# A change to a kernel

A Trainium2 kernel in raw Bass. Each change is traced through the code before it is run; then its result is given, and at the end why.

## The inputs

From the reference program:

~~~python
D_MODEL = 2048
BATCH = 1
SEQ = 512
DEPTH = 1
CHUNK = 64
D_RWKV = D_MODEL // 2
D_HGRN = D_MODEL - D_RWKV
RWKV_HEAD = 64
RWKV_HEADS = D_RWKV // RWKV_HEAD
DECAY_RANK = max(32, int(round(1.8 * D_RWKV ** 0.5 / 32)) * 32)
A_RANK = max(32, int(round(1.8 * D_RWKV ** 0.5 / 32)) * 32)
VRES_RANK = max(32, int(round(1.3 * D_RWKV ** 0.5 / 32)) * 32)
HGRN_EXPAND = 128
HGRN_HEADS = D_HGRN // HGRN_EXPAND
HGRN_HEAD_V = D_HGRN // HGRN_HEADS
RWKV_COLS = 4 * D_RWKV + DECAY_RANK + A_RANK
HGRN_COLS = 4 * D_HGRN
IN_COLS = RWKV_COLS + HGRN_COLS
ALPHA = (2 * DEPTH) ** 0.25
BETA = (8 * DEPTH) ** -0.25
LN_EPS = 1e-5
GN_EPS = 64e-5
RMS_EPS = 1e-5
LB_FLOOR = 1e-30
DEPTH_2 = 2
Q_BLOCK = 128
N_MIXERS = 2
EPS = 1e-6
A_HEADS = 16
A_NOPE = 128
A_ROPE = 64
A_QK = A_NOPE + A_ROPE
A_V = 128
A_Q_LORA = 512
A_KV_LORA = 512
A_WIDTH = A_HEADS * A_V
A_IN = A_Q_LORA + A_KV_LORA + A_ROPE + A_WIDTH
ROPE_THETA = 10000.0
B_HEADS = 8
B_HD = 128
B_V = 2 * B_HD
def setup_inputs(seed=0):
    out = dict(first_inputs(seed))
    for name, value in second_inputs(seed + 1).items():
        if name != "x":
            out[name + "_2"] = value
    return out
def setup_inputs(seed=0):
    import zlib
    import numpy as np
    out = dict(_drawn_inputs(seed))
    spreads = {}
    factors = {'w_decay_up': 8.0,
     'a0': 5.928,
     'k_k': 8.0,
     'k_a': 5.586,
     'ln_x_w': 5.898,
     'ln_x_b': 8.0,
     'g_norm_w': 4.612,
     'a_norm_2': 8.0,
     'a_q_norm_2': 8.0,
     'a_kv_norm_2': 8.0,
     'a_q_gain_2': 8.0,
     'a_k_gain_2': 8.0,
     'b_norm_2': 3.537,
     'b_q_gain_2': 6.818,
     'b_k_gain_2': 6.805,
     'b_lambda_q2_2': 11.087,
     'b_subln_2': 62.168,
     'b_lambda_k1_2': 4.473}
    for name, (base, spread) in spreads.items():
        noise = np.random.default_rng([zlib.crc32(name.encode()), seed]).standard_normal(out[name].shape)
        drawn = base * np.exp(spread * noise) if base else spread * noise
        out[name] = __import__('jax').numpy.asarray(drawn.astype(out[name].dtype))
    for name, factor in factors.items():
        out[name] = (out[name] * factor).astype(out[name].dtype)
    return out
~~~

## The kernel

This version passes the check below. Parts that the changes do not touch are left out, as marked.

~~~python
from contextlib import ExitStack
import numpy as np
import concourse.bass as bass
from concourse import mybir
ACT = mybir.ActivationFunctionType
ALU = mybir.AluOpType
AX = mybir.AxisListType
F32 = mybir.dt.float32
F32R = mybir.dt.float32r
I32 = mybir.dt.int32
P = 128
SEQ = 512
D_MODEL = 2048
KB = D_MODEL // P
TB = SEQ // P
# ... lines 16 to 18 left out
PAIRS = D_RWKV // P
# ... lines 20 to 22 left out
A_HEADS, A_NOPE, A_ROPE, A_LORA = 16, 128, 64, 512
# ... lines 24 to 65 left out
H_LEVELS = (64, 32, 16, 8, 4, 2, 1)
def constants():
    i = np.arange(P)
    ident = np.eye(P)
    blocks = (i[:, None] // 64 == i[None, :] // 64)
# ... lines 71 to 78 left out
    row = np.arange(7)[None, :] == 3 + 0 * i[:, None]
    halves = np.arange(4)[None, :] == i[:, None] // 64
    common = np.concatenate([ident, np.ones((P, P)), blocks, rot, inv_freq[i % 32][:, None],
                             np.tile(-slopes, (P, 1)), row, halves], 1)
    s, t = i[:, None] % 64, np.arange(64)[None, :]
    rwkv = [s < t, s <= t, (t % 2 == 1) & (s == t - 1), s == t]
    for m in LEVELS:
        rwkv.append((s // (2 * m) == t // (2 * m)) & ((s // m) % 2 == 1) & ((t // m) % 2 == 0))
# ... lines 87 to 96 stand in the diff
C_IDENT, C_ONES, C_BLOCKS, C_ROT, C_FREQ, C_SLOPE = 0, P, 2 * P, 3 * P, 4 * P, 4 * P + 1
C_ROW = C_SLOPE + B_HEADS
C_HALVES = C_ROW + 7
C_END = C_HALVES + 4
# ... lines 101 to 108 stand in the diff
        self.sem, self.order, self.at = sem, names.split(), 0
        self.n = len(self.order)
        assert len(set(self.order)) == self.n
    def done(self, name, turn=0):
        return turn * self.n + (self.order.index(name) + 2)
    def mark(self, name):
        assert self.order[self.at % self.n] == name, (self.order[self.at % self.n], name)
        self.at += 1
# ... lines 117 to 121 left out
    def after(self, turns=1):
        return turns * self.n + 1
T_LORA = 0
T_RWKV = T_LORA + 1
T_HGRN = T_RWKV + 4 * PAIRS
T_OUT1 = T_HGRN + 4 * H_HEADS
# ... lines 128 to 137 left out
    def take(self, name, cols, dtype=F32):
        t = self.nc.alloc_sbuf_tensor_at(name, [P, cols], dtype, offset=self.at)
        self.at += -(-4 * cols // 32) * 32
        assert self.at <= self.end, (name, self.at - self.end)
        return t
    def over(self, name, other_start, cols, dtype=F32):
        return self.nc.alloc_sbuf_tensor_at(name, [P, cols], dtype, offset=other_start)
def tokens(ap, width):
    return ap.rearrange("p (c t) -> p c t", t=width)
def spread(ap, n, width):
    return ap.unsqueeze(2).to_broadcast([ap.shape[0], n, width])
def repeat(ap, n):
    return ap.unsqueeze(1).to_broadcast([ap.shape[0], n, ap.shape[1]])
def halves(ap, m):
    v = ap.rearrange("p (x h m) -> p x h m", h=2, m=m)
    return v[:, :, 0, :], v[:, :, 1, :]
def build(nc, io):
    stack = ExitStack()
    with stack:
        sem = lambda name: stack.enter_context(nc.semaphore(name))
        steps_of = {"pe": [], "act": [], "dve": []}
        def steps(name, names):
            steps_of[name.split("_")[-1]].append(sem(name))
            return Steps(steps_of[name.split("_")[-1]][-1], names)
# ... lines 162 to 164 left out
        proj = [stack.enter_context(nc.psum_tensor(f"proj{b}", [P, 512], F32)) for b in range(4)]
        work = [stack.enter_context(nc.psum_tensor(f"work{b}", [P, 512], F32)) for b in range(4)]
# ... lines 167 to 183 left out
        ident = common[:, C_IDENT:C_IDENT + P]
# ... lines 185 to 189 left out
        xh, xl = ([tokens(x_parts[b // UNIT_KB][part][:, :], SEQ)[:, b % UNIT_KB] for b in range(KB)]
                  for part in range(2))
        mix_v = tokens(mix[:, :], SEQ)
# ... lines 193 to 205 left out
        tile_free = sem("tile_free")
# ... lines 207 to 220 left out
        def load_unit(sp, unit, slot, parts):
            sp.wait_ge(w_used, unit + 1)
            for dst, src in parts:
                sp.dma_start(dst, src).then_inc(w_loaded[slot], 16)
# ... lines 225 to 233 left out
        def split_weights(pool):
            def split(s, unit, turn, pieces=PIECES):
# ... lines 236 to 241 left out
                for q in range(pieces):
                    pool.wait_ge(hi_done, PIECES * unit + q + 1)
                    pool.tensor_tensor(part(lo_v, s, q), part(raw_v, s, q), part(hi_v, s, q).bitcast(F32),
                                       ALU.subtract).then_inc(w_split, 1)
# ... lines 246 to 263 left out
        def project(pe, unit, tile, bank, slot=0):
# ... lines 265 to 307 left out
        def load_constants(sp):
            def load(dst, src):
                sp.dma_start(dst, src).then_inc(consts_loaded, 16)
# ... lines 311 to 324 left out
        def start_pe(pe):
# ... lines 326 to 341 left out
            pe.transpose(work[0][:, 0:N1], rows1[0:N1, :], ident[0:N1, 0:N1]).then_inc(S1_PE.mark("par1"), 1)
            pe.transpose(work[1][:, 0:N2], rows2[0:N2, :], ident[0:N2, 0:N2]).then_inc(S1_PE.mark("par2"), 1)
            run(part)
            stage_end(pe, 1, [(S1_PE.sem, S1_PE.after())])
        def start_act(act):
            for n in range(KB):
                act.wait_ge(S1_PE.sem, S1_PE.done(f"x{n}"))
                act.activation(x_blocks(0, n), tokens(work[n % 4][:, :], P), ACT.Copy).then_inc(S1_ACT.mark(f"hi{n}"), 1)
            act.wait_ge(S1_PE.sem, S1_PE.done("par1"))
            act.activation(par1[:, 0:N1], work[0][:, 0:N1], ACT.Copy).then_inc(S1_ACT.mark("par1"), 1)
            act.wait_ge(S1_PE.sem, S1_PE.done("par2"))
            act.activation(par2[:, 0:N2], work[1][:, 0:N2], ACT.Copy).then_inc(S1_ACT.mark("par2"), 1)
            act.wait_ge(S1_ACT.sem, S1_ACT.done("par1"))
            act.activation(half1[:, 0:N1], par1[:, 0:N1], ACT.Copy, scale=0.5).then_inc(S1_ACT.mark("half1"), 1)
            act.wait_ge(S1_DVE.sem, S1_DVE.done("lb_d"))
            act.activation(lbt[:, 16:24], lbt[:, 8:16], ACT.Exp).then_inc(S1_ACT.mark("e_lb"), 1)
            act.wait_ge(S1_DVE.sem, S1_DVE.done("lb_rest"))
            act.activation(lbt[:, 56:64], lbt[:, 40:48], ACT.Ln, scale=2.0 ** 60).then_inc(S1_ACT.mark("l_floor"), 1)
            act.activation(lbs[:, 8:16], lbt[:, 48:56], ACT.Ln).then_inc(S1_ACT.mark("l_rest"), 1)
            stage_end(act, 1, [(S1_ACT.sem, S1_ACT.after())])
        def start_dve(dve):
            for n in range(KB):
                dve.wait_ge(S1_ACT.sem, S1_ACT.done(f"hi{n}"))
                dve.tensor_tensor(x_blocks(1, n), tokens(work[n % 4][:, :], P), x_blocks(0, n).bitcast(F32),
                                  ALU.subtract).then_inc(S1_DVE.mark(f"lo{n}"), 1)
# ... lines 367 to 371 left out
            dve.tensor_tensor(lbt[:, 8:16], logits, lbt[:, 0:8], ALU.subtract).then_inc(S1_DVE.mark("lb_d"), 1)
# ... lines 373 to 377 left out
            dve.tensor_tensor(lbt[:, 0:8], lbt[:, 32:40], lbt[:, 32:40], ALU.subtract).then_inc(S1_DVE.mark("lb"), 1)
# ... lines 379 to 386 left out
            dve.tensor_tensor(lbs[:, 16:24], lbs[:, 8:16], lbs[:, 0:8], ALU.subtract).then_inc(S1_DVE.mark("l_diff"), 1)
            stage_end(dve, 1, [(S1_DVE.sem, S1_DVE.after())])
        RSQRT = "half_bits guess rx rh rw rv ry sx sh out_"
        def rsqrt_steps(dve, steps, turn, scratch, y, w, out, tag=""):
            n = out.shape[1]
            x, h = (scratch[:, k * n:(k + 1) * n] for k in range(2))
            done = lambda ins, name: ins.then_inc(steps.mark(tag + name), 1)
# ... lines 394 to 468 left out
        HEADS = (slice(0, 64), slice(64, 128))
# ... lines 470 to 502 left out
        def rwkv_prep_pe(pe, p):
# ... lines 504 to 513 left out
            mm.then_inc(PR_PE.mark("ss"), 1)
# ... lines 515 to 521 left out
            mm.then_inc(PR_PE.mark("inv"), 1)
        def rwkv_within_pe(pe, p):
# ... lines 524 to 545 left out
            for m in LEVELS:
# ... lines 547 to 555 left out
                for c in range(NC_R):
                    for hs in HEADS:
                        _, odd = halves(tri_t[hs, c64(c)], m)
# ... lines 559 to 603 left out
        def rwkv_act(act):
            act.wait_ge(LORA_DVE.sem, LORA_DVE.done("zero_y"))
            tile_done(act, U_LORA + 1)
            act.activation(yt(0), proj[3][:, :], ACT.Copy).then_inc(tile_free, 1)
            act.wait_ge(LORA_DVE.sem, LORA_DVE.done("s"))
            act.activation(wa[0:RANK, :], wa[0:RANK, :], ACT.Tanh).then_inc(lora_tanh, 1)
            def take_tiles(p, tiles):
                for j in tiles:
                    tile_done(act, U_RWKV + 8 * p + 2 * j + 1)
                    act.activation(yt(j), proj[j][:, :], ACT.Copy).then_inc(tile_free, 1)
# ... lines 614 to 626 left out
        def rwkv_prep_act(act, p):
            need = lambda steps, name: act.wait_ge(steps.sem, steps.done(name, p))
            act.activation(lora_s[:, :], lora[:, bass.ds(p * P, P)], ACT.Copy).then_inc(PR_ACT.mark("lora"), 1)
            need(PR_PE, "lin")
            act.activation(a_gate, work[1][:, :], ACT.Tanh, bias=h1("a0", p), scale=0.5).then_inc(PR_ACT.mark("ta"), 1)
            act.activation(log_w, work[2][:, :], ACT.Tanh, bias=h1("w0", p), scale=0.5).then_inc(PR_ACT.mark("tw"), 1)
# ... lines 633 to 637 left out
            act.activation(e_inc, log_l, ACT.Exp).then_inc(PR_ACT.mark("einc"), 1)
            act.activation(e_neg, log_l, ACT.Exp, scale=-1.0).then_inc(PR_ACT.mark("eneg"), 1)
            yield
            need(PR_DVE, "Lx")
            act.activation(e_exc, e_exc, ACT.Exp).then_inc(PR_ACT.mark("eexc"), 1)
        def turn_heads(act, dst, bank):
            for q in range(2):
                for h in range(2):
                    ins = act.activation(dst.rearrange("p (b q d) -> p b q d", q=2, d=64)[HEADS[h], :, q],
# ... lines 647 to 649 left out
        def rwkv_within_act(act, p):
            need = lambda steps, name: act.wait_ge(steps.sem, steps.done(name, p))
            for name, dst, bank in (("Bs", b_t[:, :], 0), ("Vs", v_t[:, :], 3), ("Ks", k_t[:, :], 1)):
                need(RW_PE, name)
                turn_heads(act, dst, bank).then_inc(RW_ACT.mark(name), 1)
            need(RW_DVE, "s_z")
            act.activation(gate, sh[:, Z_], ACT.Tanh, scale=0.5).then_inc(RW_ACT.mark("tz"), 1)
# ... lines 657 to 675 left out
        def rwkv_dve(dve):
            for j in range(4):
                ins = dve.memset(y[:, j * Y0:j * Y0 + 1], 0.0)
            ins.then_inc(LORA_DVE.mark("zero_y"), 1)
            dve.wait_ge(tile_free, T_LORA + 1)
            dve.wait_ge(LORA_DVE.sem, LORA_DVE.done("zero_y"))
            dve.tensor_tensor(diff, y_prev(0), yt(0), ALU.subtract).then_inc(LORA_DVE.mark("d"), 1)
# ... lines 683 to 693 left out
        def shift(dve, p, j, steps, name):
            dve.wait_ge(tile_free, T_RWKV + 4 * p + j + 1)
            dve.wait_ge(steps.sem, steps.so_far(p))
            dve.tensor_tensor(diff, y_prev(j), yt(j), ALU.subtract).then_inc(steps.mark("d_" + name), 1)
# ... lines 698 to 701 left out
        def rwkv_prep_dve(dve, p):
            need = lambda steps, name: dve.wait_ge(steps.sem, steps.done(name, p))
            chain = lambda: dve.wait_ge(PR_DVE.sem, PR_DVE.so_far(p))
            done = lambda ins, name: ins.then_inc(PR_DVE.mark(name), 1)
# ... lines 706 to 726 left out
            done(dve.tensor_tensor_scan(log_l, c_rwkv[:, CR_RESET:CR_RESET + SEQ], log_w, 0.0, ALU.mult, ALU.add), "L")
# ... lines 728 to 736 left out
            done(dve.tensor_scalar(work[1][:, 16:24], work[1][:, 0:8], 1e-24, None, ALU.max), "ss")
# ... lines 738 to 744 left out
            done(dve.tensor_tensor(k_s[:, :], k_mod, e_neg, ALU.mult), "K")
# ... lines 746 to 760 left out
            done(dve.tensor_tensor(ar[:, :, 1, :], tokens(sh[:, R_], 64), tokens(e_inc, 64), ALU.mult), "R")
            yield
            yield from shift(dve, p, V_, PR_DVE, "v")
        def rwkv_within_dve(dve, p):
            need = lambda steps, name: dve.wait_ge(steps.sem, steps.done(name, p))
            chain = lambda: dve.wait_ge(RW_DVE.sem, RW_DVE.so_far(p))
            done = lambda ins, name: ins.then_inc(RW_DVE.mark(name), 1)
# ... lines 768 to 787 left out
            for n, m in enumerate(LEVELS):
                need(RW_PE, f"Y{m}")
                chain()
                done(dve.tensor_tensor(tokens(y_m, 64), tokens(work[0][:, :], 64),
                                       repeat(c_rwkv[:, CR_LEVEL + 64 * n:CR_LEVEL + 64 * (n + 1)], NC_R), ALU.mult),
# ... lines 793 to 797 left out
                _, odd = halves(tri_t, m)
                chain()
                done(dve.tensor_tensor(odd, odd, work[2][:, 0:SEQ // 2].rearrange("p (x m) -> p x m", m=m),
# ... lines 801 to 804 left out
        def rwkv_chunks_dve(dve, p, prep):
            need = lambda steps, name: dve.wait_ge(steps.sem, steps.done(name, p))
            chain = lambda: dve.wait_ge(RW_DVE.sem, RW_DVE.so_far(p))
            done = lambda ins, name: ins.then_inc(RW_DVE.mark(name), 1)
            need(RW_ACT, "Ks")
            for c in range(NC_R):
# ... lines 811 to 822 left out
                new = slice(((c + 1) % 2) * 64, ((c + 1) % 2) * 64 + 64)
# ... lines 824 to 834 left out
            done(dve.tensor_reduce(small[:, 24:32], tokens(work[3][:, :], 64), AX.X, ALU.add), "gmean")
            chain()
            done(dve.scalar_tensor_tensor(tokens(g_cen, 64), spread(small[:, 24:32], NC_R, 64), -1.0 / 64,
                                          tokens(work[3][:, :], 64), ALU.mult, ALU.add), "gcen")
            need(RW_ACT, "gsq")
            done(dve.tensor_reduce(small[:, 24:32], tokens(g_sq, 64), AX.X, ALU.add), "gvar")
# ... lines 841 to 844 left out
            done(dve.tensor_tensor(tokens(g_cen, 64), tokens(g_cen, 64), spread(small[:, 32:40], NC_R, 64), ALU.mult),
# ... lines 846 to 859 left out
        def out_half(pe, st_, i, j, h):
# ... lines 861 to 865 left out
            for k in range(UNIT_KB):
                b = h * UNIT_KB + k
                pe.wait_ge(st_.lo.sem, st_.lo.done(f"lo{b}"))
                mm = multiply(pe, proj[j % 4][:, :], hi_v[:, s, k], lo_v[:, s, k],
# ... lines 870 to 887 left out
        def out_split_act(act, st_, blocks):
            for k in blocks:
                act.activation(st_.o_hi[k], st_.source[:, k], ACT.Copy).then_inc(st_.hi.mark(f"hi{k}"), 1)
        def out_split_dve(dve, st_, blocks):
            for k in blocks:
                dve.wait_ge(st_.hi.sem, st_.hi.done(f"hi{k}"))
                dve.tensor_tensor(st_.o_lo[k], st_.source[:, k], st_.o_hi[k].bitcast(F32),
                                  ALU.subtract).then_inc(st_.lo.mark(f"lo{k}"), 1)
        FIRST, LAST = range(UNIT_KB), range(UNIT_KB, KB)
        def flat(ap):
            return ap.rearrange("p a t -> p (a t)")
        o_hi4 = tokens(nc.alloc_sbuf_tensor_at("o_hi4", [P, KB * SEQ], F32R, offset=stage_start)[:, :], SEQ)
        o_lo4 = tokens(nc.alloc_sbuf_tensor_at("o_lo4", [P, KB * SEQ], F32R, offset=o_start)[:, :], SEQ)
# ... lines 901 to 908 stand in the diff
                hg_steps.append(f"D{H_LEVELS[n + 1]}")
            hg_steps.append(f"Q{m} K{m}")
# ... lines 911 to 917 stand in the diff
        hy = a3.take("hy", 4 * SEQ)
        hyt = tokens(hy[:, :], SEQ)
        sig = a3.take("sig", 2 * SEQ)
# ... lines 921 to 927 stand in the diff
        kd_t = a3.take("kd_tok", SEQ)
# ... lines 929 to 934 stand in the diff
                yield from project(pe, U_HGRN + 8 * h + 2 * j, T_HGRN + 4 * h + j, j, U_HGRN + 2 * j)
        def hgrn_pe(pe):
            part = hgrn_project(pe, 1)
            for parts in hgrn_mix_pe(pe, 0, 14):
                run(part, 2 * parts)
            run(part)
            with pe.Fori(2, H_HEADS) as i:
                part = hgrn_project(pe, i)
                for parts in hgrn_mix_pe(pe, i - 1):
                    run(part, 2 * parts)
                run(part)
            part = out_first_halves(pe, OUT1)
            for parts in hgrn_mix_pe(pe, H_HEADS - 1):
                run(part, 2 * parts)
            run(part)
# ... lines 950 to 959 stand in the diff
            for c in range(TB):
                cs = slice(c * P, (c + 1) * P)
                mm = pe.matmul(work[3][:, cs], ht[2][:, cs], sig[:, cs], start=True, stop=True)
            mm.then_inc(HG_PE.mark("diag"), 1)
# ... lines 964 to 978 stand in the diff
            mm.then_inc(HG_PE.mark("KV"), 1)
            yield 2
            need(HG_DVE, "a1")
            for c in range(TB):
                cs = slice(c * P, (c + 1) * P)
                if c:
                    need(HG_DVE, f"S{c}")
                    pe.matmul(work[0][:, cs], hst[:, (c % 2) * P:(c % 2) * P + P], ht[5][:, cs],
                              start=True, stop=False)
                pe.matmul(work[0][:, cs], i_t[:, cs], att[:, cs], start=(c == 0), stop=True)\
                  .then_inc(HG_PE.mark(f"O{c}"), 1)
            yield 1
            need(HG_ACT, "osq")
            for b in range(TB):
                mm = pe.matmul(work[2][:, b:b + 1], ht[8][:, b * P:(b + 1) * P], ones[:, 0:1], start=True, stop=True)
            mm.then_inc(HG_PE.mark("ss"), 1)
            yield 2
            need(HG_DVE, "out_")
            for b in range(TB):
                mm = pe.transpose(work[3][:, b * P:(b + 1) * P], h_small[:, 4 + b:5 + b].to_broadcast([P, P]), ident)
            mm.then_inc(HG_PE.mark("inv"), 1)
        def hgrn_act(act):
            act.preload_act_table_set("natural_log_exp_and_others")
            act.dma_start(c_hgrn[:, :], io["c_hgrn"]).then_inc(hgrn_consts, 16)
# ... lines 1003 to 1009 stand in the diff
                take_tiles(i)
            hgrn_mix_act(act, H_HEADS - 1)
            OUT1.hi.marked_in_loop(UNIT_KB)
            stage_end(act, 3, [(HG_ACT.sem, HG_ACT.after(H_HEADS))])
        def hgrn_mix_act(act, h):
            need = lambda steps, name: act.wait_ge(steps.sem, steps.done(name, h))
            chain = lambda: act.wait_ge(HG_ACT.sem, HG_ACT.so_far(h))
            step = lambda name, out, in_, func, **kw: act.activation(out, in_, func, **kw)\
                .then_inc(HG_ACT.mark(name), 1)
            t = [x[:, :] for x in ht]
            lb_col = lambda n: lbs[:, bass.ds(8 * n + h, 1)]
            act.activation(flat(o_hi4[:, bass.ds(h, 1), :]), flat(mix_v[:, bass.ds(h, 1), :]), ACT.Copy)\
               .then_inc(OUT1.hi.sem, 1)
            need(HG_DVE, "clip")
            step("e", sig[:, :], sig[:, :], ACT.Exp, scale=-1.0)
            chain()
            step("l", sig[:, :], sig[:, :], ACT.Ln, bias=1.0)
            chain()
            step("s", sig[:, :], sig[:, :], ACT.Exp, scale=-1.0)
            act.wait_ge(tile_free, T_HGRN + 4 * h + HF + 1)
            step("af", t[0], hyt[:, HF], ACT.Abs)
            chain()
# ... lines 1032 to 1037 stand in the diff
            chain()
            step("e2", t[3], t[3], ACT.Exp, scale=-1.0)
            chain()
            step("l2", t[3], t[3], ACT.Ln, bias=1.0)
            need(HG_DVE, "b")
            step("eb", t[6], t[4], ACT.Exp)
            need(HG_DVE, "dl")
# ... lines 1045 to 1064 stand in the diff
            OUT1.lo.marked_in_loop(UNIT_KB)
            stage_end(dve, 3, [(HG_DVE.sem, HG_DVE.after(H_HEADS))])
        def hgrn_mix_dve(dve, h):
            need = lambda steps, name: dve.wait_ge(steps.sem, steps.done(name, h))
            chain = lambda: dve.wait_ge(HG_DVE.sem, HG_DVE.so_far(h))
            done = lambda ins, name: ins.then_inc(HG_DVE.mark(name), 1)
            t = [x[:, :] for x in ht]
            lb_col = lambda n: lbs[:, bass.ds(8 * n + h, 1)]
            dve.wait_ge(tile_free, T_HGRN + 4 * h + 2)
            chain()
            done(dve.tensor_scalar(sig[:, :], hy[:, 0:2 * SEQ], -40.0, None, ALU.max), "clip")
            dve.wait_ge(OUT1.hi.sem, h + 2)
            part = lambda v: flat(v[:, bass.ds(h, 1), :])
            dve.tensor_tensor(part(o_lo4), part(mix_v), part(o_hi4).bitcast(F32), ALU.subtract).then_inc(OUT1.lo.sem, 1)
            need(HG_ACT, "s")
            done(dve.tensor_tensor(sig[:, :], sig[:, :], hy[:, 0:2 * SEQ], ALU.mult), "qz")
# ... lines 1081 to 1087 stand in the diff
            chain()
            done(dve.tensor_tensor(t[1], t[1], t[3], ALU.add), "lf")
            chain()
            done(dve.tensor_tensor_scan(t[4], c_hgrn[:, CH_RESET:CH_RESET + SEQ], t[1], 0.0, ALU.mult, ALU.add), "b")
            need(HG_ACT, "eb")
            done(dve.tensor_tensor(t[5], sig[:, 0:SEQ], t[6], ALU.mult), "qh")
# ... lines 1094 to 1114 stand in the diff
                done(dve.tensor_tensor(odd, odd, masked[:, :].rearrange("p (x m) -> p x m", m=m), ALU.add), f"a{m}")
            differences(0)
# ... lines 1117 to 1134 stand in the diff
            need(HG_PE, "KV")
            for c in range(1, TB):
                new = hst[:, (c % 2) * P:(c % 2) * P + P]
                kv = work[1][:, (c - 1) * P:c * P]
                if c == 1:
                    done(dve.tensor_copy(new, kv), "S1")
                else:
                    chain()
                    if c == 3:
                        need(HG_PE, "O1")
                    done(dve.scalar_tensor_tensor(new, hst[:, ((c - 1) % 2) * P:((c - 1) % 2) * P + P],
                                                  t[6][:, c * P - 1:c * P], kv, ALU.mult, ALU.add), f"S{c}")
            need(HG_PE, "ss")
            done(dve.tensor_scalar(work[2][:, 16:20], work[2][:, 0:4], 1.0 / P, RMS_EPS, ALU.mult, ALU.add), "ms")
            rsqrt(dve, HG_DVE, h, work[2][:, 16:24], h_small[:, 0:4], h_small[:, 8:12], h_small[:, 4:8])
            need(HG_PE, "inv")
# ... lines 1151 to 1154 left out
        def token_sums(pe, bank, block, column):
            for b in range(TB):
                mm = pe.matmul(bank[:, bass.ds(column(b), 1)], block[:, b * P:(b + 1) * P], ones[:, 0:1],
                               start=True, stop=True)
            return mm
        STRIP = 32
        def strip(bank, row):
            return bank[row * STRIP:(row + 1) * STRIP, :]
        def row_sums(pe, bank, row, block, left=None, first=True, last=True):
            left = ones[:, 0:STRIP] if left is None else left
            return pe.matmul(strip(bank, row), left, block, start=first, stop=last)
        def rows_by_token(pe, bank, rows):
            pe.sem_inc(pe_waited, 1)
            for b in range(TB):
                mm = pe.transpose(bank[:, b * P:(b + 1) * P], rows[:, b * P:(b + 1) * P], ident)
            return mm
        def rows_in(bank, x, n):
            return bank[:, :].rearrange("p (b r z) -> p r b z", r=4, z=STRIP)[:, x:x + n, :, 0]
        def token_values(pe, bank, values):
            for b in range(TB):
                mm = pe.transpose(bank[:, b * P:(b + 1) * P], values[:, b:b + 1].to_broadcast([P, P]), ident)
# ... lines 1176 to 1179 left out
        res = tokens(a4.take("alpha_x_plus_y", KB * SEQ)[:, :], SEQ)
# ... lines 1181 to 1219 left out
        def out1_dve(dve):
# ... lines 1221 to 1225 left out
            def add_tile(i, j):
# ... lines 1227 to 1230 left out
                dve.scalar_tensor_tensor(res[:, c], res[:, c], ALPHA, proj[j % 4][:, :],
# ... lines 1232 to 1239 left out
                dve.tensor_tensor(d4[:, :], res[:, c], work[1][:, :], ALU.subtract).then_inc(d_made, 1)
# ... lines 1241 to 1289 left out
        MLA_BANK = lambda j: (j + 1) % 4
# ... lines 1291 to 1339 left out
        def lat_act(act):
            pos = io["positions_2"]
            act.dma_start(pos_i[:, :], pos.to_broadcast([P, SEQ])).then_inc(pos_loaded, 16)
            act.dma_start(pos_col_i[:, :], pos.rearrange("a (b t) -> t (a b)", t=P), allow_slow_non_contiguous=True)\
               .then_inc(pos_loaded, 16)
            for k in range(KB):
# ... lines 1346 to 1348 left out
                act.activation(xh[k], mix_v[:, k], ACT.Copy, scale=p2("a_norm", k)).then_inc(LN_ACT.mark(f"hi{k}"), 1)
# ... lines 1350 to 1354 left out
            act.activation(r_all[:, :], work[1][:, :], ACT.Copy).then_inc(LN_ACT.mark("rinv"), 1)
            def gate_tanhs(i):
                for j in range(4):
                    act.wait_ge(tile_free, T_GATE + 4 * i + j + 1)
                    act.activation(g_tanh[j % 2][:, :], g_raw[j % 2][:, :], ACT.Tanh, scale=0.5).then_inc(gate_tanh, 1)
# ... lines 1360 to 1370 left out
            act.activation(ss_rope[:, :], work[0][:, 0:TB], ACT.Copy).then_inc(POS_ACT.mark("ssp"), 1)
# ... lines 1372 to 1383 left out
        def latent_high(act, blocks):
            for k in blocks:
                act.wait_ge(LN2_DVE.sem, LN2_DVE.done(f"n{k}"))
                act.activation(lat_hi[:, k], normed(k), ACT.Copy).then_inc(LN2_ACT.mark(f"hi{k}"), 1)
        def lat_dve(dve):
            chain = lambda: dve.wait_ge(LN_DVE.sem, LN_DVE.so_far())
            done = lambda ins, name: ins.then_inc(LN_DVE.mark(name), 1)
# ... lines 1391 to 1394 left out
            done(dve.tensor_tensor(n_small[:, 16:20], md, md, ALU.mult), "mm")
# ... lines 1396 to 1434 left out
            done = lambda ins, name: ins.then_inc(POS.mark(name), 1)
# ... lines 1436 to 1467 left out
            def scaled(dst, unit, bank):
                tile_done(dve, unit)
                dve.tensor_tensor(dst, bank[:, :], r_all[:, :], ALU.mult).then_inc(tile_free, 1)
# ... lines 1471 to 1522 left out
        def latent_norm(dve, x, name):
            chain = lambda: dve.wait_ge(LN2_DVE.sem, LN2_DVE.so_far())
            done = lambda ins, step: ins.then_inc(LN2_DVE.mark(step), 1)
# ... lines 1526 to 1542 left out
        def lat_weights(sp):
            gates_at = 2 * A_LORA + A_ROPE
            out_weights(sp, GATES, a_w_in[:, gates_at:gates_at + D_MODEL])
            for h in range(2):
                slot = (U_KPE + h) % SLOTS
                src = a_w_in[h * 1024:(h + 1) * 1024, 2 * A_LORA:2 * A_LORA + A_ROPE]\
# ... lines 1549 to 1662 left out
        def mla_scale_pe(pe, p, part):
# ... lines 1664 to 1690 left out
            for h in range(2):
                token_values(pe, work[2 + h], m_small[:, 8 + 4 * h:12 + 4 * h]).then_inc(MA_PE.mark(f"inv{h}"), 1)
# ... lines 1693 to 1737 left out
        def rope_square(act, p):
            tile_done(act, U_MLA + 4 * p + 1)
            act.activation(m_sq[2][:, :], proj[MLA_BANK(2)][:, :], ACT.Square).then_inc(MA_ACT.mark("sq2"), 1)
        def mla_heads_act(act, p, split=lambda blocks: None):
# ... lines 1742 to 1747 left out
            act.activation(m_e[0][:, :], work[2][:, :], ACT.Copy).then_inc(MA_ACT.mark("rows"), 1)
            split(range(3, 4))
            def take_values(h):
                act.wait_ge(tile_free, T_MLA + 7 * p + 5 + h)
                tile_done(act, U_MLA + 4 * p + UNIT_OF[5 + h])
                act.activation(m_vr[h][:, :], proj[MLA_BANK(5 + h)][:, :], ACT.Copy).then_inc(tile_free, 1)
            take_values(0)
            high = lambda out, x, name: act.activation(out, x, ACT.Copy).then_inc(MA_ACT.mark(name), 1)
# ... lines 1756 to 1760 left out
            for h in range(2):
                need(MA_PE, f"vt{h}")
                act.activation(m_vt[h][:, :], work[h][:, :], ACT.Copy).then_inc(MA_ACT.mark(f"vt{h}"), 1)
# ... lines 1764 to 1770 left out
            for k in pipe:
                if k < HB:
                    need(MA_DVE, f"nb{k}")
                    act.activation(m_e[k % 2][:, :], m_sc[k % 2][:, :], ACT.Exp, bias=m_row[:, 2 + k % 2:3 + k % 2],
                                   scale=m_small[:, k:k + 1], accum_out=m_row[:, 4 + k % 2:5 + k % 2])\
# ... lines 1776 to 1792 left out
        def take_tile(dve, p, j):
# ... lines 1794 to 1800 left out
            if j == 2:
                dve.wait_ge(MA_ACT.sem, MA_ACT.done("sq2", p))
                ins = dve.tensor_scalar(dst, proj[MLA_BANK(j)][:, :], p2("q_rope"), None, ALU.mult)
            else:
                ins = dve.tensor_copy(dst, proj[MLA_BANK(j)][:, :])
            ins.then_inc(tile_free, 1)
# ... lines 1807 to 1809 left out
        def mla_heads_dve(dve, p, take_next, split=lambda blocks: None):
            need = lambda steps, name: dve.wait_ge(steps.sem, steps.done(name, p))
            chain = lambda: dve.wait_ge(MA_DVE.sem, MA_DVE.so_far(p))
            done = lambda ins, name: ins.then_inc(MA_DVE.mark(name), 1)
# ... lines 1814 to 1891 left out
        def add_tile(dve, st_, i, j, group=None):
# ... lines 1893 to 1896 left out
            dve.tensor_tensor(out, h, proj[j % 4][:, :], ALU.add).then_inc(tile_free, 1)
# ... lines 1898 to 1929 left out
        def norm_b_high(act, blocks):
            for k in blocks:
                act.activation(xh[k], mix_v[:, k], ACT.Copy, scale=p2("b_norm", k)).then_inc(NB_ACT.mark(f"hi{k}"), 1)
        def norm_b_low(dve, blocks):
            for k in blocks:
                dve.wait_ge(NB_ACT.sem, NB_ACT.done(f"hi{k}"))
                dve.scalar_tensor_tensor(xl[k], mix_v[:, k], p2("b_norm", k), xh[k].bitcast(F32),
                                         ALU.mult, ALU.subtract).then_inc(NB_DVE.mark(f"lo{k}"), 1)
# ... lines 1938 to 2014 left out
        def diff_pe(pe):
# ... lines 2016 to 2026 left out
            pe.wait_ge(DP_DVE.sem, DP_DVE.done("l2"))
# ... lines 2028 to 2044 left out
        def diff_scale_pe(pe, p, part):
# ... lines 2046 to 2062 left out
            for c in range(2):
                token_values(pe, work[2 + c], d_small[:, 8 + 4 * c:12 + 4 * c]).then_inc(DI_PE.mark(f"inv{c}"), 1)
# ... lines 2065 to 2107 left out
        def diff_act(act):
            pos = io["positions_2"]
            act.dma_start(d_pos_i[:, :], pos.to_broadcast([P, SEQ])).then_inc(dpos_loaded, 16)
# ... lines 2111 to 2113 left out
            act.activation(d_r[:, :], work[1][:, :], ACT.Copy).then_inc(NB_ACT.mark("rinv"), 1)
# ... lines 2115 to 2118 left out
            act.activation(lam[:, 2:4], work[2][:, 0:2], ACT.Exp).then_inc(DP_ACT.mark("lexp"), 1)
# ... lines 2120 to 2127 left out
        def diff_heads_act(act, p, before_scores=lambda: None):
# ... lines 2129 to 2134 left out
            act.activation(d_vt[:, 0:SEQ], work[2][:, :], ACT.Copy).then_inc(DI_ACT.mark("rows"), 1)
# ... lines 2136 to 2139 left out
            for c in range(2):
                act.activation(dq_hi[c][:, :], d_q[c][:, :], ACT.Copy).then_inc(DI_ACT.mark(f"hq{c}"), 1)
            def gate_tanh_of(x):
                act.wait_ge(tile_free, T_DIFF + 8 * p + 7 + x)
                act.activation(d_gt[:, :], d_gr[:, :], ACT.Tanh, scale=0.5).then_inc(DI_ACT.mark(f"t{x}"), 1)
            gate_tanh_of(0)
            for c in range(2):
                need(DI_DVE, f"k{c}")
                act.activation(dk_hi[c][:, :], d_k[c][:, :], ACT.Copy).then_inc(DI_ACT.mark(f"hk{c}"), 1)
            before_scores()
            gate_tanh_of(1)
            for k in dpipe:
                if k < TB:
                    for c, x in enumerate("ab"):
# ... lines 2154 to 2156 left out
                        act.activation(d_e[c][:, :], d_sc[c][:, :], ACT.Exp, bias=d_row[:, 2 + c:3 + c],
                                       scale=d_small[:, 4 * c + k:4 * c + k + 1], accum_out=d_row[:, 4 + c:5 + c])\
                           .then_inc(DI_ACT.mark(f"e{x}{k}"), 1)
                if 1 <= k <= TB:
# ... lines 2161 to 2163 left out
                    act.activation(d_pt[:, :], work[2][:, :], ACT.Copy).then_inc(DI_ACT.mark(f"pT{k - 1}"), 1)
                if k >= 2:
                    need(DI_PE, f"V{k - 2}")
                    act.activation(tokens(d_v[:, :], SEQ)[:, :, (k - 2) * P:(k - 1) * P], tokens(work[3][:, 0:256], P),
                                   ACT.Copy).then_inc(DI_ACT.mark(f"o{k - 2}"), 1)
            act.wait_ge(DI_ACT.sem, DI_ACT.so_far(p))
            for x in range(2):
                act.activation(d_sq[x][:, :], d_v[:, x * SEQ:(x + 1) * SEQ], ACT.Square).then_inc(DI_ACT.mark(f"osq{x}"), 1)
        def diff_dve(dve):
# ... lines 2173 to 2175 left out
            done = lambda ins, name: ins.then_inc(DP_DVE.mark(name), 1)
# ... lines 2177 to 2210 left out
        def diff_heads_dve(dve, p, before_scores=lambda: None):
            need = lambda steps, name: dve.wait_ge(steps.sem, steps.done(name, p))
            chain = lambda: dve.wait_ge(DI_DVE.sem, DI_DVE.so_far(p))
            done = lambda ins, name: ins.then_inc(DI_DVE.mark(name), 1)
            gate = lambda x: flat(mix2_v[:, bass.ds(2 * p + x, 1), :])
            rs, nsl = d_small[:, 0:16], d_small[:, 48:56]
            def take(j, dst):
                chain()
                tile_done(dve, U_DIFF + 16 * p + 2 * j + 1)
                dve.tensor_tensor(dst, proj[j % 4][:, :], d_r[:, :], ALU.mult).then_inc(tile_free, 1)
# ... lines 2221 to 2313 left out
        def out3_act(act):
            out_split_act(act, OUT3, LAST)
            with act.Fori(0, KB // 4) as i:
                for b in range(TB):
                    act.wait_ge(OT_PE.sem, OT_PE.done(f"t{b}", i))
                    cols = bass.ds(4 * P * i, 4 * P)
                    act.activation(y_tok_v[:, b, cols], work[b][:, :], ACT.Copy).then_inc(OT_ACT.mark(f"b{b}"), 1)
# ... lines 2321 to 2412 left out
~~~

## The check

Each version is built for the chip and then run in the instruction-level simulator with its race detector on. The run must end, and the outputs must be finite and agree with the reference within bounds. A version can fail by a data race, a semaphore race, a deadlock, NaN or inf, wrong values, a read of memory that it has not written, or a refusal by the build. The simulator fills memory that was never written with NaN and refuses most reads of bytes that still belong to an earlier tile.

## Change 1, to the kernel above

~~~diff
--- before.py
+++ after.py
@@ -87,10 +87,11 @@
     rwkv.append(np.tile(np.arange(SEQ) % CHUNK != 0, (P, 1)))
     rwkv = np.concatenate(rwkv, 1)
     s = i[:, None]
-    hgrn = [ident]
+    hgrn = [ident, ident[::-1]]
     for m in H_LEVELS:
         odd = np.array([c for c in range(P) if (c // m) % 2 == 1])[None, :]
-        hgrn.append((s // (2 * m) == odd // (2 * m)) & ((s // m) % 2 == 0))
+        level = (s // (2 * m) == odd // (2 * m)) & ((s // m) % 2 == 0)
+        hgrn += [level, level[::-1]]
     hgrn.append(np.tile(np.arange(SEQ) % P != 0, (P, 1)))
     hgrn = np.concatenate(hgrn, 1)
     return [np.ascontiguousarray(x, dtype=np.float32) for x in (common, rwkv, hgrn)]
@@ -101,8 +102,8 @@
 CR_AR, CR_PAIR, CR_EYE, CR_LEVEL = 0, 128, 192, 256
 CR_RESET = CR_LEVEL + 64 * len(LEVELS)
 CR_END = CR_RESET + SEQ
-CH_EYE, CH_LEVEL = 0, P
-CH_RESET = CH_LEVEL + 64 * len(H_LEVELS)
+CH_EYE, CH_LEVEL = 0, 2 * P
+CH_RESET = CH_LEVEL + P * len(H_LEVELS)
 CH_END = CH_RESET + SEQ
 class Steps:
     def __init__(self, sem, names):
@@ -901,8 +902,8 @@
         OUT1 = OutStage("out1", 4, U_OUT1, T_OUT1, mix_v, *([v[:, b] for b in range(KB)] for v in (o_hi4, o_lo4)))
         OUT1.o_hi_at = stage_start
         hl = lambda text: " ".join(text.format(m) for m in H_LEVELS)
-        HG_PE = steps("hg_pe", "kd it diag " + hl("L{0}") + " KV O0 O1 O2 O3 ss inv")
-        HG_ACT = steps("hg_act", "e l s af ef lf k dd e2 l2 eb ekd " + hl("E{0}") + " kd it o osq")
+        HG_PE = steps("hg_pe", "it kd diag " + hl("L{0}") + " KV O0 O1 O2 O3 ss inv")
+        HG_ACT = steps("hg_act", "e l s af ef lf it k dd e2 l2 eb ekd " + hl("F{0} E{0}").replace("E64", "E64 kd") + " o osq")
         hg_steps = ["clip qz ls lsn mx lf b qh dl kd D64"]
         for n, m in enumerate(H_LEVELS):
             if n + 1 < len(H_LEVELS):
@@ -911,7 +912,6 @@
             hg_steps.append("att" if n == 0 else "m{0} a{0}".format(H_LEVELS[n - 1]))
         hg_steps.append("m1 a1 S1 S2 S3 ms " + RSQRT + " o1 out")
         HG_DVE = steps("hg_dve", " ".join(hg_steps))
-        k_zeroed = sem("k_zeroed")
         hgrn_consts = sem("hgrn_consts")
         a3 = Arena(nc, stage_start + 4 * UNIT_KB * SEQ, nc.sbuf_usable_end)
         c_hgrn = a3.take("c_hgrn", CH_END)
@@ -921,7 +921,7 @@
         ht = [a3.take(f"hg_tmp{n}", SEQ) for n in range(10)]
         de = [a3.take(f"decay{n}", SEQ) for n in range(2)]
         qe = [a3.take(f"q_level{n}", SEQ // 2) for n in range(2)]
-        ke = [a3.take(f"k_level{n}", SEQ) for n in range(2)]
+        ke = [a3.take(f"k_level{n}", SEQ // 2) for n in range(2)]
         masked = a3.take("masked", SEQ // 2)
         att = a3.take("att", SEQ)
         i_t = a3.take("i_tok", SEQ)
@@ -929,6 +929,13 @@
         hst = a3.take("h_state", 2 * P)
         h_small = a3.take("h_small", 3 * 4)
         HQ, HZ, HF, HI = range(4)
+        def in_pairs(v):
+            return v.rearrange("p (g q t) -> p g q t", q=2, t=P)
+        def straight_and_back(v):
+            v = in_pairs(v)
+            return v[:, :, 0], v[:, :, 1, ::-1]
+        def blocks(v, m, h):
+            return v.rearrange("p g (x h m) -> p g x h m", h=2, m=m)[:, :, :, h]
         HGRN_COL = (0, 3 * D_HGRN, D_HGRN, 2 * D_HGRN)
         def hgrn_project(pe, h):
             for j in range(4):
@@ -950,10 +957,13 @@
             stage_end(pe, 3, [(HG_PE.sem, HG_PE.after(H_HEADS))])
         def hgrn_mix_pe(pe, h, before=12):
             need = lambda steps, name: pe.wait_ge(steps.sem, steps.done(name, h))
+            yield 2
             pe.wait_ge(HG_DVE.sem, HG_DVE.after(h))
-            yield before
-            need(HG_DVE, "kd")
-            for name, src, bank in (("kd", ht[9][:, :], 0), ("it", hyt[:, HI], 1)):
+            pe.wait_ge(tile_free, T_HGRN + 4 * h + HI + 1)
+            for name, src, bank in (("it", hyt[:, HI], 1), ("kd", ht[9][:, :], 2)):
+                if name == "kd":
+                    yield before - 2
+                    need(HG_DVE, "kd")
                 for c in range(TB):
                     mm = pe.transpose(work[bank][:, c * P:(c + 1) * P], src[:, c * P:(c + 1) * P], ident)
                 mm.then_inc(HG_PE.mark(name), 1)
@@ -964,15 +974,16 @@
             for n, m in enumerate(H_LEVELS):
                 yield 2
                 need(HG_DVE, f"K{m}")
+                if n == 0:
+                    need(HG_ACT, "kd")
                 if n == 1:
                     need(HG_DVE, "att")
                 if n >= 2:
                     need(HG_DVE, f"m{H_LEVELS[n - 2]}")
-                for c in range(TB):
-                    mm = pe.matmul(work[2 + n % 2][:, c * 64:(c + 1) * 64], ke[n % 2][:, c * P:(c + 1) * P],
-                                   qe[n % 2][:, c * 64:(c + 1) * 64], start=True, stop=True)
+                for g in range(TB // 2):
+                    gs = slice(g * P, (g + 1) * P)
+                    mm = pe.matmul(work[2 + n % 2][:, gs], ke[n % 2][:, gs], qe[n % 2][:, gs], start=True, stop=True)
                 mm.then_inc(HG_PE.mark(f"L{m}"), 1)
-            need(HG_ACT, "it")
             for c in range(TB - 1):
                 cs = slice(c * P, (c + 1) * P)
                 mm = pe.matmul(work[1][:, cs], kd_t[:, cs], i_t[:, cs], start=True, stop=True)
@@ -1003,7 +1014,12 @@
             def take_tiles(h):
                 for j in range(4):
                     tile_done(act, U_HGRN + 8 * h + 2 * j + 1)
-                    act.activation(hyt[:, j], proj[j][:, :], ACT.Copy).then_inc(tile_free, 1)
+                    if j == HI:
+                        for q, out in enumerate(straight_and_back(hyt[:, j])):
+                            ins = act.activation(out, in_pairs(proj[j][:, :])[:, :, q], ACT.Copy)
+                    else:
+                        ins = act.activation(hyt[:, j], proj[j][:, :], ACT.Copy)
+                    ins.then_inc(tile_free, 1)
             take_tiles(0)
             with act.Fori(1, H_HEADS) as i:
                 hgrn_mix_act(act, i - 1)
@@ -1032,6 +1048,8 @@
             step("ef", t[0], t[0], ACT.Exp, scale=-1.0)
             chain()
             step("lf", t[0], t[0], ACT.Ln, bias=1.0)
+            need(HG_PE, "it")
+            step("it", i_t[:, :], work[1][:, :], ACT.Copy)
             need(HG_DVE, "lsn")
             step("k", t[2], t[2], ACT.Exp, bias=lb_col(1))
             step("dd", t[3], t[1], ACT.Abs, bias=lb_col(2))
@@ -1045,20 +1063,18 @@
             step("ekd", t[7], t[7], ACT.Exp)
             for n, m in enumerate(H_LEVELS):
                 need(HG_DVE, f"D{m}")
-                step(f"E{m}", de[n % 2][:, :], de[n % 2][:, :], ACT.Exp)
-            need(HG_PE, "kd")
-            step("kd", kd_t[:, :], work[0][:, :], ACT.Copy)
-            need(HG_PE, "it")
-            step("it", i_t[:, :], work[1][:, :], ACT.Copy)
+                d_even, d_odd = halves(de[n % 2][:, :], m)
+                e_even, e_odd = halves(work[n % 2][:, :], m)
+                step(f"F{m}", e_odd, d_odd, ACT.Exp)
+                step(f"E{m}", e_even, d_even, ACT.Exp, scale=-1.0)
+                if n == 0:
+                    need(HG_PE, "kd")
+                    step("kd", kd_t[:, :], work[2][:, :], ACT.Copy)
             need(HG_PE, "O3")
             step("o", t[7], work[0][:, :], ACT.Copy)
             chain()
             step("osq", t[8], t[7], ACT.Square)
         def hgrn_dve(dve):
-            for n in range(2):
-                ins = dve.memset(ke[n][:, :], 0.0)
-            ins.then_inc(k_zeroed, 1)
-            dve.wait_ge(k_zeroed, 1)
             dve.wait_ge(hgrn_consts, 16)
             with dve.Fori(0, H_HEADS) as h:
                 hgrn_mix_dve(dve, h)
@@ -1081,7 +1097,9 @@
             need(HG_ACT, "lf")
             done(dve.scalar_tensor_tensor(t[1], hyt[:, HF], 0.0, t[0], ALU.min, ALU.subtract), "ls")
             chain()
-            done(dve.tensor_tensor(t[2], t[1], hyt[:, HF], ALU.subtract), "lsn")
+            for q, out in enumerate(straight_and_back(t[2])):
+                ins = dve.tensor_tensor(out, in_pairs(t[1])[:, :, q], in_pairs(hyt[:, HF])[:, :, q], ALU.subtract)
+            done(ins, "lsn")
             need(HG_ACT, "dd")
             done(dve.tensor_scalar(t[1], t[1], lb_col(1), lb_col(0), ALU.add, ALU.max), "mx")
             need(HG_ACT, "l2")
@@ -1094,21 +1112,21 @@
             ends = tokens(t[4], P)[:, :, P - 1:P].to_broadcast([P, TB, P])
             done(dve.tensor_tensor(tokens(t[7], P), ends, tokens(t[4], P), ALU.subtract), "dl")
             need(HG_ACT, "ekd")
-            done(dve.tensor_tensor(t[9], t[2], t[7], ALU.mult), "kd")
+            for q, left in enumerate(straight_and_back(t[7])):
+                ins = dve.tensor_tensor(in_pairs(t[9])[:, :, q], in_pairs(t[2])[:, :, q], left, ALU.mult)
+            done(ins, "kd")
             def differences(n):
                 m = H_LEVELS[n]
-                b_even, b_odd = halves(t[4], m)
-                d_even, d_odd = halves(de[n % 2][:, :], m)
-                ref = b_even[:, :, m - 1:m].to_broadcast([P, SEQ // (2 * m), m])
+                b = tokens(t[4], 2 * m)
                 chain()
-                dve.tensor_tensor(d_odd, b_odd, ref, ALU.subtract)
-                done(dve.tensor_tensor(d_even, ref, b_even, ALU.subtract), f"D{m}")
+                done(dve.tensor_tensor(tokens(de[n % 2][:, :], 2 * m), b,
+                                       b[:, :, m - 1:m].to_broadcast([P, SEQ // (2 * m), 2 * m]), ALU.subtract), f"D{m}")
             def add_level(n):
                 m = H_LEVELS[n]
                 need(HG_PE, f"L{m}")
                 chain()
-                done(dve.tensor_tensor(tokens(masked[:, :], 64), tokens(work[2 + n % 2][:, 0:SEQ // 2], 64),
-                                       repeat(c_hgrn[:, CH_LEVEL + 64 * n:CH_LEVEL + 64 * (n + 1)], TB), ALU.mult),
+                done(dve.tensor_tensor(tokens(masked[:, :], P), tokens(work[2 + n % 2][:, 0:SEQ // 2], P),
+                                       repeat(c_hgrn[:, CH_LEVEL + P * n:CH_LEVEL + P * (n + 1)], TB // 2), ALU.mult),
                      f"m{m}")
                 _, odd = halves(att[:, :], m)
                 chain()
@@ -1117,18 +1135,22 @@
             for n, m in enumerate(H_LEVELS):
                 if n + 1 < len(H_LEVELS):
                     differences(n + 1)
-                need(HG_ACT, f"E{m}")
+                need(HG_ACT, f"F{m}")
                 if n >= 2:
                     need(HG_PE, f"L{H_LEVELS[n - 2]}")
-                e_even, e_odd = halves(de[n % 2][:, :], m)
+                e_odd = halves(work[n % 2][:, :], m)[1]
                 q_odd = halves(sig[:, 0:SEQ], m)[1]
                 done(dve.tensor_tensor(qe[n % 2][:, :].rearrange("p (x m) -> p x m", m=m), q_odd, e_odd, ALU.mult),
                      f"Q{m}")
-                done(dve.tensor_tensor(halves(ke[n % 2][:, :], m)[0], halves(t[2], m)[0], e_even, ALU.mult), f"K{m}")
+                need(HG_ACT, f"E{m}")
+                for q, e in enumerate(straight_and_back(work[n % 2][:, :])):
+                    ins = dve.tensor_tensor(blocks(tokens(ke[n % 2][:, :], P), m, q), blocks(in_pairs(t[2])[:, :, q], m, q),
+                                            blocks(e, m, q), ALU.mult)
+                done(ins, f"K{m}")
                 if n == 0:
                     need(HG_PE, "diag")
-                    done(dve.tensor_tensor(tokens(att[:, :], P), tokens(work[3][:, :], P),
-                                           repeat(c_hgrn[:, CH_EYE:CH_EYE + P], TB), ALU.mult), "att")
+                    done(dve.tensor_tensor(tokens(att[:, :], 2 * P), tokens(work[3][:, :], 2 * P),
+                                           repeat(c_hgrn[:, CH_EYE:CH_EYE + 2 * P], TB // 2), ALU.mult), "att")
                 else:
                     add_level(n - 1)
             add_level(len(H_LEVELS) - 1)
~~~

### Trace

1. Hunks in order.
- Constants: `ident[::-1]` and, per level, a row-reversed mask; `CH_LEVEL = 2 * P`, 128 columns per level.
- Step lists: PE order "it kd diag"; ACT gains F{m}, moves it and kd; `k_zeroed` removed.
- `ke` halves to 256 columns; views `in_pairs`, `straight_and_back`, `blocks`.
- PE: "it" goes early into work[1], "kd" into work[2]; level matmuls become two of 128x128; `need(HG_ACT, "it")` removed, `need(HG_ACT, "kd")` added at n == 0.
- ACT: the HI tile is stored with odd chunks reversed; the i_t copy is early; the exponentials go to work[n % 2] instead of back into `de`.
- DVE: lsn and kd use reversed odd chunks; one signed difference per level; Q waits F, K waits E; masks 128 wide.

2. Constants. Columns are 256 (two eyes) + 7*128 = 896 + 512 (reset). `CH_RESET = CH_LEVEL + P * 7` = 1152 and `CH_END` = 1664, which matches. Growth is 576 columns = 2304 B, against 2*256*4 = 2048 B saved in `ke`: net 256 B. The arena's total cannot be formed from the printed lines.

3. Mark order. `hl("F{0} E{0}").replace("E64", "E64 kd")` gives F64 E64 kd F32 E32 and so on. The code marks lf, it, k, dd, e2, l2, eb, ekd, F64, E64, kd, F32. The builder's assert holds. PE marks it, kd, diag, L64, also in order.

4. Do the reversed layouts agree? For an odd chunk, position r holds token 127-r. lsn is written through `v[:, :, 1, ::-1]`, so t[2] (and k) is reversed. kd multiplies reversed k by `straight_and_back(t[7])`, so t[9] is reversed. i_t comes from the reversed HI tile. KV contracts kd_t with i_t, both reversed, so the sum is unchanged. att rows for odd chunks come from reversed k, and i_t rows match them. The diagonal mask is `ident[::-1]` for those chunks. These agree.

5. Is `ke` fully written without the memset? At m = 64, q = 0 writes h = 0 (columns 0-63 of each group) and q = 1 writes h = 1 (64-127). A token in an even block has (127-s)//m odd, so reversed even blocks do land at h = 1. At m = 1, q = 0 fills even columns and q = 1 fills odd columns. Every column is written at every level. Rows belonging to the other chunk produce cross terms, and `level` or `level[::-1]` zeroes them. The memset was not needed.

6. Signs: F is exp(b - ref) on odd blocks, at most 1. E has `scale=-1.0` on even blocks, exp(ref - b), also at most 1. No overflow. Free dimensions of K's operands are g, x, m: three, and only `e` is in PSUM. The ACT writes to PSUM are F32. These operands satisfy the printed rules.

7. Removed wait `need(HG_ACT, "it")` before KV: at n == 0 PE waits ACT's kd mark, which follows it in ACT's count. i_t and kd_t are therefore both ready. L64 writes work[2] only after that kd mark, so the copy out of work[2] is finished.

8. Early "it": PE waits `HG_DVE.after(h)`, so DVE's S reads of work[1] in head h-1 are done, and waits tile_free 4h+4 beyond T_HGRN, after the reversed copy. ACT waits PE's it before the k step. Is there a cycle? The yield of 2 before it runs four parts of the next head's projection, whose banks were freed by `take_tiles(h)` before `hgrn_mix_act(h)`. In the last head the parts are OUT1 halves, whose lo marks need only clip and the hi mark, both before it. No cycle appears. The yields still total `before` (2 + before - 2).

9. Reuse of `de`: D16 overwrites de[0] at n = 1, after K64 waited E64, so ACT has finished both reads. Reuse of work[0]: F16 waits D16, which follows K64 in DVE's marks. O0 waits a1, after K1, and KV in work[1] follows K1's wait, after K2. Across levels the banks are separated.

10. Within one level: is work[n % 2] ever used by two engines at once? ACT issues
`step(f"F{m}", e_odd, d_odd, ACT.Exp)` and immediately
`step(f"E{m}", e_even, d_even, ACT.Exp, scale=-1.0)`,
with no wait between. Both outputs are views of `work[n % 2]`. DVE does `need(HG_ACT, f"F{m}")`, then Q{m} reads `e_odd = halves(work[n % 2][:, :], m)[1]`. `need(HG_ACT, f"E{m}")` comes only after Q{m}.
For n = 0: D64 lets ACT write F64 to work[0] columns 64-127, 192-255 and so on. At F64's increment DVE may read those columns, while ACT writes E64 to columns 0-63, 128-191 and so on. The bytes differ, but this is one 2 KiB bank on all 128 partitions.

11. Could another wait order Q64 and E64? Before Q, DVE has only F64, and D32 was issued earlier. ACT's E64 has no wait on DVE's Q64. For n = 2, the wait on L64 says nothing of E16. At n = 6 the same pair uses work[0] with alternating columns. The pair is unordered at all seven levels of all eight heads. The Trainium skill's PSUM page says ScalarE and VectorE on one bank and quadrant at once collide even at disjoint columns, with wrong read data, so guarding must be by bank. The old code had these values in SBUF `de`, where disjoint columns were harmless.

12. Is the overlap real in time? Q starts when F's increment lands, and E is next on ACT with 256 elements per partition and its input already there. ACT's only delay is its fixed overhead, and Q has 256 elements as well. The windows meet unless DVE arrives late.

13. Remaining pairs: DVE reads masks from work[2 + n % 2] while PE writes the other bank; L16 waits m64. K{m} waits E{m}, and ACT's next write goes to the other bank, or to SBUF for kd and o.

14. Weighing: layouts, masks, counts and buffer reuse hold. The one fault found is Q{m} reading work[n % 2] while E{m} writes the same bank, first at level 64 of head 0. It should be met as a PSUM bank conflict, with nothing ordering the two accesses. What remains in its favour is that the bytes are disjoint, should the detector judge by bytes alone.

Verdict before the run: it fails with a data race (chance of passing: 24 in 100).

### Result

The version failed with a data race.

~~~text
PsumBankConflict: PSUM bank conflict (core 0): DVE READ(work0) and the earlier Activation WRITE(work0) both use PSUM bank 4, partitions 0-31, and nothing orders them: the earlier instruction is Activation instruction #326 and engine DVE is only synchronized with Activation instructions through #325.
Prior Instruction I-13094 : ACT Activation out=[dt.float32@work0_set:[[512, 128], [128, 4], [1, 64]]] in=[dt.float32@decay0_119_set:[[512, 128], [128, 4], [1, 64]], 0, -1, 0] func=ActivationFunctionType.Exp  update:S[hg_act]++1
Current Instruction I-15066 : DVE TensorTensor wait:S[hg_act]>=R[DVE_tmp_15063] out=[dt.float32@q_level0_121_set:[[256, 128], [1, 256]]] in=[dt.float32@sig_108_set+64:[[1024, 128], [128, 4], [1, 64]], dt.float32@work0_set+64:[[512, 128], [128, 4], [1, 64]]] op=AluOpType.mult  update:S[hg_dve]++1
~~~

## Trying a fix

Steps 10 and 11 found this fault. The DVE READ(work0) is Q64, synchronized through Activation #325, F64; the Activation WRITE(work0), #326, is E64. Q{m} must wait E{m} at every level; that wait, placed before Q{m}, also covers F{m} and K{m}.

~~~diff
--- before.py
+++ after.py
@@ -1136,5 +1136,5 @@
                 if n + 1 < len(H_LEVELS):
                     differences(n + 1)
-                need(HG_ACT, f"F{m}")
+                need(HG_ACT, f"E{m}")
                 if n >= 2:
                     need(HG_PE, f"L{H_LEVELS[n - 2]}")
@@ -1143,5 +1143,4 @@
                 done(dve.tensor_tensor(qe[n % 2][:, :].rearrange("p (x m) -> p x m", m=m), q_odd, e_odd, ALU.mult),
                      f"Q{m}")
-                need(HG_ACT, f"E{m}")
                 for q, e in enumerate(straight_and_back(work[n % 2][:, :])):
                     ins = dve.tensor_tensor(blocks(tokens(ke[n % 2][:, :], P), m, q), blocks(in_pairs(t[2])[:, :, q], m, q),
~~~

E{m} is the last write of ACT to work[n % 2] before the next use of that bank, which waits D two levels on, after K{m}. No mark or space changes. E{m} waits only D{m}, already issued by DVE, so no cycle arises. The remaining risk is a second fault behind the first, in the early transpose of it, a left-out line or the reversed views; the printed orders and layouts agree. Chance of passing: 86 in 100.

The patched version passed the check.

The run confirms the moved wait in the simulator; the patched version was not run on a chip. It cures the fault, giving up the overlap of Q{m} with E{m}. "Must" is too strong: E{m} could wait Q{m} instead. "D two levels on" fails for levels 2 and 1, whose banks go next to KV and O0, after K{m}. "E{m} waits only D{m}" omits `need(HG_PE, "kd")`, ahead of E32.

## Why change 1 failed

The deciding rule is the one on the Trainium skill's PSUM page that step 11 cites: exclusion between engines goes by bank and quadrant, not by column. Before the change one in-place activation on SBUF `de` made both halves, and DVE waited for it ahead of Q. A chip would be harmed when the two overlap: that page measured error 1004 and wrong read data for a ScalarE write with a VectorE read.

The trace in hindsight. The verdict before the run was right, and steps 10 and 11 decided it. Recounted and holding: 256 + 896 + 512 = 1664, the net growth of 256 B, and seven levels in eight heads. Step 12's claim that the windows meet in time is a guess about timing that the message does not settle; it reports missing order. The result settles step 14's doubt: between two engines in PSUM the detector judges by bank and quadrant, not by bytes. The patched version's pass supports steps 3 to 9 on layouts, signs, marks and bank reuse, in the simulator. Step 2 left the arena total open, and the build got past it.

To carry over. When a change moves an intermediate from SBUF to PSUM, check that each access to it is ordered, one way or the other, against every read or write by another engine in the same bank and quadrant, not just against the write of the columns it reads. A producer split into two marked writes needs this check for both.
